# A change to a kernel

A Trainium2 kernel in Tile. Each change is traced through the code before it is run; then its result is given, and at the end why.

## The inputs

From the reference program:

~~~python
D_MODEL = 1024
BATCH = 1
SEQ = 256
DEPTH = 4
DEC_BATCH = 8
DEC_SEQ = 1
PAST_LEN = 2048
PAGE_SIZE = 128
N_MIXERS = 3
N_A = (DEPTH + 2) // 3
N_B = (DEPTH + 1) // 3
N_C = DEPTH // 3
CONV_A_W = 3
POOL_WINDOWS = (2, 4, 8, 16)
N_POOL_GROUPS = len(POOL_WINDOWS)
POOL_GROUP = D_MODEL // N_POOL_GROUPS
POOL_HIST = max(POOL_WINDOWS) - 1
CONV_C_W = 31
C_INNER = D_MODEL
MLP_HIDDEN = 4 * D_MODEL
EPS = 1e-6
kernel_name = "hybrid_conv_pool_conformer_decoder_step"
_first_inputs = setup_inputs
_narrow_inputs = setup_inputs
~~~

The reference program's inputs, by name, type and shape:

~~~text
x_prompt: float32 [1, 256, 1024]
x_sample: float32 [8, 1, 1024]
state_conv_a: float32 [2, 8, 2, 1024]
state_pool: float32 [1, 8, 15, 1024]
state_conv_c: float32 [1, 8, 30, 1024]
norm_mix_g: float32 [4, 1024]
norm_mlp_g: float32 [4, 1024]
norm_final_g: float32 [1024]
a_w_in: float32 [2, 1024, 3072]
a_conv_w: float32 [2, 3, 1024]
a_w_out: float32 [2, 1024, 1024]
b_w_group: float32 [1, 4, 256, 256]
b_scale: float32 [1, 1024]
c_w_pw1: float32 [1, 1024, 2048]
c_b_pw1: float32 [1, 2048]
c_conv_w: float32 [1, 31, 1024]
c_conv_b: float32 [1, 1024]
c_ln_g: float32 [1, 1024]
c_ln_b: float32 [1, 1024]
c_w_pw2: float32 [1, 1024, 1024]
c_b_pw2: float32 [1, 1024]
mlp_w1: float32 [4, 1024, 4096]
mlp_w2: float32 [4, 4096, 1024]
~~~

## The kernel

This version passes the check below.

~~~python
from contextlib import ExitStack
import concourse.bass as bass
import concourse.tile as tile
from concourse import mybir
from concourse._compat import with_exitstack
from concourse.masks import make_identity
F32 = mybir.dt.float32
F32R = mybir.dt.float32r
AF = mybir.ActivationFunctionType
ALU = mybir.AluOpType
D = 1024
NB = D // 128
SEQ = 256
DB = 8
T = SEQ + DB
EPS = 1e-6
HID = 4096
RING = 5
STAGE = 3
@with_exitstack
def decoder_trunk(ctx: ExitStack, tc: tile.TileContext, i, o):
    nc = tc.nc
    P = 128
    const = ctx.enter_context(tc.tile_pool(name="const", bufs=1))
    wst = ctx.enter_context(tc.tile_pool(name="wst", bufs=STAGE))
    wsp = ctx.enter_context(tc.tile_pool(name="wsp", bufs=RING))
    act = ctx.enter_context(tc.tile_pool(name="act", bufs=1))
    tmp = ctx.enter_context(tc.tile_pool(name="tmp", bufs=2))
    io = ctx.enter_context(tc.tile_pool(name="io", bufs=2))
    pmm = ctx.enter_context(tc.tile_pool(name="pmm", bufs=6, space=bass.MemoryType.PSUM))
    pst = ctx.enter_context(tc.tile_pool(name="pst", bufs=1, space=bass.MemoryType.PSUM))
    ptp = ctx.enter_context(tc.tile_pool(name="ptp", bufs=1, space=bass.MemoryType.PSUM))
    ctx.enter_context(tc.manual_schedule())
    ident = const.tile([P, P], F32, name="ident")
    ones = const.tile([P, P], F32, name="ones")
    def unit(w, r0, c0):
        return w[r0:r0 + 1024, c0:c0 + 256].rearrange("(k p) c -> p k c", p=P)
    units = []
    def mixer_units(layer):
        kind = layer % 3
        if kind == 0:
            w, wo = i["a_w_in"][layer // 3], i["a_w_out"][layer // 3]
            for j in range(4):
                for part in (1, 2, 0):
                    units.append(unit(w, 0, part * D + j * 256))
            for j in range(4):
                units.append(unit(wo, 0, j * 256))
        elif kind == 1:
            units.append(i["b_w_group"][0].rearrange("g (k p) e -> p (g k) e", p=P))
        else:
            for j in range(4):
                for part in (1, 0):
                    units.append(unit(i["c_w_pw1"][0], 0, part * D + j * 256))
            for j in range(4):
                units.append(unit(i["c_w_pw2"][0], 0, j * 256))
    def mlp_units(layer):
        for h in range(2):
            for j in range(8):
                units.append(unit(i["mlp_w1"][layer], 0, h * 2048 + j * 256))
            for j in range(4):
                for g in range(2):
                    units.append(unit(i["mlp_w2"][layer], h * 2048 + g * 1024, j * 256))
    for layer in range(4):
        mixer_units(layer)
        mlp_units(layer)
    staged = {}
    split = {}
    background = []
    nxt_load = [0]
    nxt_split = [0]
    taken = [0]
    lo_engine = [nc.vector]
    def load_to(n):
        while nxt_load[0] < min(n, len(units)):
            u = nxt_load[0]
            t = wst.tile([P, 8, 256], F32, tag="wst", name="wst")
            if u == 0:
                nc.sync.dma_start(out=t[:, 0:4], in_=units[u][:, 0:4])
                load_xin(1)
                nc.sync.dma_start(out=t[:, 4:8], in_=units[u][:, 4:8])
            else:
                nc.sync.dma_start(out=t, in_=units[u])
            staged[u] = t
            nxt_load[0] += 1
    def split_to(n):
        while nxt_split[0] < min(n, len(units)):
            u = nxt_split[0]
            nxt_split[0] += 1
            background.extend((u, k) for k in range(0, 8, 2))
    def piece(u, k):
        if k == 0:
            load_to(u + STAGE)
            split[u] = (
                wsp.tile([P, 8, 256], F32R, tag="whi", name="whi"),
                wsp.tile([P, 8, 256], F32R, tag="wlo", name="wlo"),
            )
        st, (hi, lo) = staged[u], split[u]
        nc.scalar.copy(hi[:, k:k + 2], st[:, k:k + 2])
        lo_engine[0].tensor_tensor(
            out=lo[:, k:k + 2], in0=st[:, k:k + 2], in1=hi[:, k:k + 2].bitcast(F32), op=ALU.subtract
        )
        if k == 6:
            staged.pop(u)
    def pump(n):
        n += min(n, max(0, len(background) - 4))
        for _ in range(min(n, len(background))):
            piece(*background.pop(0))
    def next_unit(begun=False):
        u = taken[0]
        taken[0] += 1
        while background and background[0][0] <= u and not begun:
            piece(*background.pop(0))
        split.pop(u - 1, None)
        return split[u]
    def done_units():
        split_to(taken[0] + RING)
    tails = []
    def tick():
        while tails:
            tails.pop(0)()
    later = []
    def run_later(n):
        for _ in range(min(n, len(later))):
            later.pop(0)()
    def mm(ps, w, c, k, xh, xl, n, first, last):
        hi, lo = w
        s = slice(c * P, (c + 1) * P)
        nc.tensor.matmul(ps[:, :n], hi[:, k, s], xh[:, :n], start=first, stop=False)
        nc.tensor.matmul(ps[:, :n], hi[:, k, s], xl[:, :n], start=False, stop=False)
        nc.tensor.matmul(ps[:, :n], lo[:, k, s], xh[:, :n], start=False, stop=last)
    def psum():
        return pmm.tile([P, 512], F32, tag="mm", name="mm")
    nc.gpsimd.memset(ones, 1.0)
    make_identity(nc, ident)
    xin = wsp.tile([P, 2, D], F32, tag="whi", name="xin")
    early = wsp.tile([P, 2, D], F32, tag="wlo", name="early")
    xs, sta = early[:DB, 0], early[:32, 1]
    vrows = io.tile([P, 5, P], F32, tag="io", name="vrows")
    pv = const.tile([P, 424], F32, name="pv")
    def load_xin(h):
        s = slice(h * 512, (h + 1) * 512)
        nc.sync.dma_start(out=xin[:, :, s], in_=i["x_prompt"][0, :, s].rearrange("(b p) d -> p b d", p=P))
    def load_vec(slot, r0, v):
        nc.sync.dma_start(out=vrows[r0:r0 + v.shape[0], slot, :], in_=v)
    def rows(ap):
        return ap.rearrange("l (k p) -> (l k) p", p=P)
    load_xin(0)
    nc.sync.dma_start(out=vrows[0:32, 0, :], in_=rows(i["norm_mix_g"]))
    nc.sync.dma_start(out=xs, in_=i["x_sample"].rearrange("b l d -> (b l) d"))
    load_to(2)
    cw = i["c_conv_w"][0].rearrange("t (k p) -> (t k) p", p=P)
    load_vec(1, 0, i["a_conv_w"].rearrange("l t (k p) -> (l t k) p", p=P))
    load_vec(1, 48, rows(i["norm_mlp_g"]))
    load_vec(1, 80, i["norm_final_g"].rearrange("(k p) -> k p", p=P))
    load_vec(1, 88, rows(i["b_scale"]))
    for r0, name in ((0, "c_b_pw1"), (16, "c_conv_b"), (24, "c_ln_g"), (32, "c_ln_b"), (40, "c_b_pw2")):
        load_vec(2, r0, rows(i[name]))
    load_vec(3, 0, cw[0:128])
    load_vec(4, 0, cw[128:248])
    nc.sync.dma_start(out=sta, in_=i["state_conv_a"].rearrange("l b t d -> (l b t) d"))
    V0 = {"mix": 0, "acw": 32, "mlp": 80, "fin": 112, "bsc": 120, "bpw1": 128, "cb": 144, "lng": 152, "lnb": 160,
          "bpw2": 168, "ccw": 176}
    def col(name, k):
        c = V0[name] + k
        return pv[:, c:c + 1]
    def vectors(slots):
        for slot, n, c0 in slots:
            ps = psum()
            nc.tensor.transpose(ps[:, 0:n], vrows[0:n, slot, :], ident[:n, :n])
            nc.vector.tensor_copy(out=pv[:, c0:c0 + n], in_=ps[:, 0:n])
    xall = act.tile([P, NB, T], F32, name="xall")
    x = [xall[:, k, :] for k in range(NB)]
    xh = [act.tile([P, T + DB], F32R, name=f"xh{k}") for k in range(NB)]
    xl = [act.tile([P, T + DB], F32R, name=f"xl{k}") for k in range(NB)]
    acc = act.tile([P, T], F32, name="acc")
    r = act.tile([P, T], F32, name="r")
    r2 = act.tile([P, T], F32, name="r2")
    def split_x(src, g, h, l):
        if g is None:
            nc.scalar.copy(h, src)
            tails.append(
                lambda: nc.vector.tensor_tensor(out=l, in0=src, in1=h.bitcast(F32), op=ALU.subtract)
            )
        else:
            nc.scalar.activation(h, src, AF.Copy, scale=g)
            tails.append(
                lambda: nc.vector.scalar_tensor_tensor(
                    out=l, in0=src, scalar=g, in1=h.bitcast(F32), op0=ALU.mult, op1=ALU.subtract
                )
            )
    def add_square(k):
        if k == 0:
            nc.scalar.activation(acc, x[k], AF.Square)
        else:
            sq = tmp.tile([P, T], F32, tag="sq", name="sq")
            nc.scalar.activation(sq, x[k], AF.Square)
            nc.gpsimd.tensor_tensor(out=acc, in0=acc, in1=sq, op=ALU.add)
    def x_ready(k, g):
        split_x(x[k], g(k), xh[k][:, :T], xl[k][:, :T])
        add_square(k)
    def rsqrt(v, s, out):
        nc.scalar.activation(s, v, AF.Sqrt)
        nc.vector.reciprocal(out, s)
        nc.vector.tensor_tensor(out=s, in0=out, in1=out, op=ALU.mult)
        nc.vector.scalar_tensor_tensor(out=s, in0=s, scalar=-0.5, in1=v, op0=ALU.mult, op1=ALU.mult)
        nc.vector.scalar_tensor_tensor(out=out, in0=s, scalar=1.5, in1=out, op0=ALU.add, op1=ALU.mult)
    def mean(out, sums):
        nc.vector.tensor_scalar(out=out, in0=sums, scalar1=1.0 / D, scalar2=EPS, op0=ALU.mult, op1=ALU.add)
    def root_tiles(n):
        return (
            tmp.tile([P, n], F32, tag="rv", name="rv", bufs=1),
            tmp.tile([P, n], F32, tag="rs", name="rs", bufs=1),
        )
    def stat_chain():
        ss = pst.tile([P, T], F32, tag="st", name="st")
        nc.tensor.matmul(ss, ones, acc, start=True, stop=True)
        v, s = root_tiles(T)
        mean(v, ss)
        rsqrt(v, s, r)
    def opening_unit(uh, ul, parts=None):
        w = next_unit(parts is not None)
        pss = [psum(), psum()]
        for k in range(NB):
            if parts:
                parts(k)
            elif k == NB - 1:
                tick()
            for c in range(2):
                mm(pss[c], w, c, k, uh[k], ul[k], T, k == 0, k == NB - 1)
        done_units()
        return pss
    def behind(evac, c, ps, flush=False):
        run_later(1)
        rest = evac(c, ps)
        if flush:
            rest()
            tick()
            pump(2)
        else:
            pump(2)
            tick()
            rest()
    def blocks(uh, ul, evac, flush=False):
        w = next_unit()
        for c in range(2):
            ps = psum()
            for k in range(NB):
                mm(ps, w, c, k, uh[k], ul[k], T, k == 0, k == NB - 1)
            if c == 1:
                done_units()
            behind(evac, c, ps, flush and c == 1)
    def opened(pss, evac):
        for c in range(2):
            behind(evac, c, pss[c])
    def wave(n, uh, ul, before):
        ws = [next_unit() for _ in range(n)]
        pss = [psum() for _ in range(2 * n)]
        for k in range(NB):
            before(k)
            for j, ps in enumerate(pss):
                mm(ps, ws[j // 2], j % 2, k, uh[k], ul[k], T, k == 0, k == NB - 1)
        done_units()
        return pss
    def load_x(k):
        ps = psum()
        s = slice(k * P, (k + 1) * P)
        nc.tensor.transpose(ps[:, 0:128], xin[:, 0, s], ident)
        nc.tensor.transpose(ps[:, 128:256], xin[:, 1, s], ident)
        nc.tensor.transpose(ps[:, 256:264], xs[:, s], ident[:DB, :DB])
        nc.vector.tensor_copy(out=x[k], in_=ps[:, :T])
        tick()
        g = col("mix", k)
        nc.scalar.activation(xh[k][:, :T], ps[:, :T], AF.Copy, scale=g)
        tails.append(
            lambda: nc.vector.scalar_tensor_tensor(
                out=xl[k][:, :T], in0=x[k], scalar=g, in1=xh[k][:, :T].bitcast(F32), op0=ALU.mult, op1=ALU.subtract
            )
        )
    apre = [const.tile([P, NB, DB], F32, name=f"apre{l}") for l in range(2)]
    cpre = const.tile([P, NB, DB], F32, name="cpre")
    held = {}
    def prepare_a():
        st = sta
        ps = psum()
        for k in range(NB):
            nc.tensor.transpose(ps[:, k * 32:(k + 1) * 32], st[:, k * P:(k + 1) * P], ident[:32, :32])
        sa = tmp.tile([P, NB, 2, DB, 2], F32, tag="sa", name="sa", bufs=1)
        nc.vector.tensor_copy(out=sa.rearrange("p k l b t -> p (k l b t)"), in_=ps[:, :256])
        for l in range(2):
            part = tmp.tile([P, NB, DB], F32, tag="sp", name="sp", bufs=1)
            for t, dst in ((0, part), (1, apre[l])):
                c0 = V0["acw"] + (l * 3 + t) * 8
                wt = pv[:, c0:c0 + 8].rearrange("p (k o) -> p k o", o=1).to_broadcast([P, NB, DB])
                nc.gpsimd.tensor_tensor(out=dst, in0=sa[:, :, l, :, t], in1=wt, op=ALU.mult)
            nc.gpsimd.tensor_tensor(out=apre[l], in0=apre[l], in1=part, op=ALU.add)
    def selector(name, n, skip, width):
        t = const.tile([n * width, n], F32, name=name)
        nc.gpsimd.memset(t, 1.0)
        nc.gpsimd.affine_select(
            out=t, in_=t, compare_op=ALU.is_ge, fill=0.0, base=-skip, pattern=[[-width, n]], channel_multiplier=1
        )
        nc.gpsimd.affine_select(
            out=t, in_=t, compare_op=ALU.is_ge, fill=0.0, base=width - 1, pattern=[[width, n]], channel_multiplier=-1
        )
        return t
    band = {}
    def pool_bands():
        edge = const.tile([P, 15], F32, name="edge")
        nc.gpsimd.memset(edge, 1.0)
        nc.gpsimd.affine_select(
            out=edge, in_=edge, compare_op=ALU.is_ge, fill=0.0, base=0, pattern=[[1, 15]], channel_multiplier=-1
        )
        count = const.tile([P, 15], F32, name="count")
        for c in range(15):
            nc.gpsimd.affine_select(
                out=edge[:, c:c + 1], in_=edge[:, c:c + 1], compare_op=ALU.not_equal, fill=-float(c), base=-c,
                pattern=[[0, 1]], channel_multiplier=1,
            )
            nc.gpsimd.memset(count[:, c:c + 1], 1.0 / (c + 1.0))
        band["count"] = count
        for g in range(4):
            win = 2 << g
            t = tmp.tile([P, 272], F32, tag="sa", name="bnd", bufs=1)
            full = t[:, 128:272]
            nc.gpsimd.memset(full, 1.0 / win)
            nc.gpsimd.affine_select(
                out=full, in_=full, compare_op=ALU.is_ge, fill=0.0, base=0, pattern=[[1, 144]], channel_multiplier=-1
            )
            nc.gpsimd.affine_select(
                out=full, in_=full, compare_op=ALU.is_ge, fill=0.0, base=win - 1, pattern=[[-1, 144]],
                channel_multiplier=1,
            )
            nc.gpsimd.tensor_tensor(out=t[:, 128:256], in0=t[:, 128:256], in1=ident, op=ALU.subtract)
            nc.gpsimd.tensor_copy(out=t[:, 0:128], in_=t[:, 128:256])
            nc.gpsimd.tensor_copy(out=t[:, 0:win - 1], in_=edge[:, 0:win - 1])
            band[g] = act.tile([P, 272], F32R, tag=f"gs{g}", name=f"band{g}")
            nc.scalar.copy(band[g], t)
            few = const.tile([16, DB], F32, name=f"few{g}")
            nc.gpsimd.memset(few, 0.0)
            for base, value in ((0, 1.0 / win - 1.0), (-8, 1.0 / win)):
                nc.gpsimd.affine_select(
                    out=few, in_=few, compare_op=ALU.not_equal, fill=value, base=base, pattern=[[-1, DB]],
                    channel_multiplier=1,
                )
            band["few", g] = const.tile([16, DB], F32R, name=f"fewr{g}")
            nc.scalar.copy(band["few", g], few)
    def load_b():
        held["b"] = io.tile([120, D], F32, tag="io", name="stb")
        nc.sync.dma_start(out=held["b"], in_=i["state_pool"][0].rearrange("b t d -> (b t) d"))
        held["sel"] = [selector(f"selb{g}", DB, 16 - (2 << g), 15) for g in range(4)]
    def prepare_b():
        st, sel = held.pop("b"), held.pop("sel")
        ps = psum()
        for k in range(NB):
            nc.tensor.matmul(ps[:, k * DB:(k + 1) * DB], st[:, k * P:(k + 1) * P], sel[k // 2], start=True, stop=True)
        bpre = tmp.tile([P, NB, DB], F32, tag="sp", name="bpre", bufs=1)
        nc.vector.tensor_copy(out=bpre.rearrange("p k b -> p (k b)"), in_=ps[:, :64])
        for k in range(NB):
            split_x(bpre[:, k, :], None, xh[k][:, T:], xl[k][:, T:])
        tick()
    def load_c(h):
        if h == 0:
            held["w"] = io.tile([120, D], F32, tag="io", name="wrow")
            for b in range(4):
                nc.sync.dma_start(out=held["w"][30 * b:30 * b + 30, :], in_=i["c_conv_w"][0, 0:30, :])
            held["sel"] = selector("selc", 4, 0, 30)
        st = io.tile([120, D], F32, tag="io", name="stc")
        nc.sync.dma_start(out=st, in_=i["state_conv_c"][0, 4 * h:4 * h + 4].rearrange("b t d -> (b t) d"))
        held["c"] = st
    def prepare_c(h):
        st = held.pop("c")
        nc.gpsimd.tensor_tensor(out=st, in0=st, in1=held["w"], op=ALU.mult)
        def sums():
            ps = psum()
            for k in range(NB):
                nc.tensor.matmul(
                    ps[:, k * 4:(k + 1) * 4], st[:, k * P:(k + 1) * P], held["sel"], start=True, stop=True
                )
            nc.vector.tensor_copy(
                out=cpre[:, :, 4 * h:4 * h + 4], in_=ps[:, :32].rearrange("p (k b) -> p k b", k=NB)
            )
        later.append(sums)
    class RowsOut:
        def __init__(self, finish, scale=None):
            self.finish, self.scale = finish, scale
        def put(self, k, src):
            if k == 0:
                self.t = io.tile([P, D], F32, tag="io", name="rows")
            if k % 4 == 0:
                self.ps = ptp.tile([P, 512], F32, tag="tp", name="tp")
            c = (k % 4) * P
            nc.tensor.transpose(self.ps[:, c:c + P], src, ident)
            if k % 4 == 3:
                dst = self.t[:, (k - 3) * P:(k + 1) * P]
                if self.scale is None:
                    nc.scalar.copy(dst, self.ps)
                else:
                    nc.scalar.activation(dst, self.ps, AF.Copy, scale=self.scale)
            if k == NB - 1:
                self.finish(self.t)
    def add_x(k, ps, ready, bias=None):
        if bias is None:
            nc.vector.tensor_tensor(out=x[k], in0=ps[:, :T], in1=x[k], op=ALU.add)
        else:
            nc.vector.scalar_tensor_tensor(
                out=x[k], in0=ps[:, :T], scalar=bias, in1=x[k], op0=ALU.add, op1=ALU.add
            )
        return lambda: ready(k)
    def hidden(n):
        return (
            [act.tile([P, T], F32R, tag=f"uh{m}", name=f"uh{m}") for m in range(n)],
            [act.tile([P, T], F32R, tag=f"ul{m}", name=f"ul{m}") for m in range(n)],
        )
    def mixer_a(l, ready, parts=None, extra=None):
        uh, ul = hidden(NB)
        def finish(t):
            nc.gpsimd.dma_start(out=o["new_conv_a_prompt"][l, 0], in_=t[118:120, :])
            nc.gpsimd.dma_start(out=o["new_conv_a_sample"][l, :, 1, :], in_=t[120:128, :])
        out_rows = RowsOut(finish)
        cs, zs, chs = {}, {}, {}
        def evac_c(e, ps):
            t1 = tmp.tile([P, T], F32, tag="t1", name="t1")
            nc.vector.tensor_tensor(out=t1, in0=ps[:, :T], in1=r2, op=ALU.mult)
            cs[e] = t1
            return lambda: None
        def evac_h(e, ps):
            ch = tmp.tile([P, 2 + T], F32, tag="ch", name="ch", bufs=3)
            nc.gpsimd.memset(ch[:, 0:2], 0.0)
            nc.vector.tensor_tensor(out=ch[:, 2:2 + T], in0=ps[:, :T], in1=cs.pop(e), op=ALU.mult)
            z = tmp.tile([P, T], F32, tag="z", name="z")
            def more():
                for t in (1, 0):
                    nc.vector.scalar_tensor_tensor(
                        out=z[:, :SEQ], in0=ch[:, t:t + SEQ], scalar=col("acw", (l * 3 + t) * 8 + e),
                        in1=z[:, :SEQ], op0=ALU.mult, op1=ALU.add,
                    )
                nc.gpsimd.tensor_tensor(out=z[:, SEQ:], in0=z[:, SEQ:], in1=apre[l][:, e, :], op=ALU.add)
                nc.gpsimd.tensor_tensor(out=z, in0=z, in1=r, op=ALU.mult)
            def rest():
                nc.scalar.activation(z, ch[:, 2:2 + T], AF.Copy, scale=col("acw", (l * 3 + 2) * 8 + e))
                tails.append(more)
            zs[e] = z
            chs[e] = ch
            return rest
        def evac_b(e, ps):
            later.append(lambda ch=chs.pop(e): out_rows.put(e, ch[:, 2 + T - P:2 + T]))
            u = tmp.tile([P, T], F32, tag="u", name="u")
            nc.vector.tensor_tensor(out=u, in0=ps[:, :T], in1=zs.pop(e), op=ALU.mult)
            return lambda: split_x(u, None, uh[e], ul[e])
        for j in range(4):
            for part in (evac_c, evac_h, evac_b):
                ev = lambda c, ps: part(2 * j + c, ps)
                if j == 0 and part is evac_c:
                    pss = opening_unit(xh, xl, parts)
                    if extra:
                        extra()
                    stat_chain()
                    nc.vector.tensor_tensor(out=r2, in0=r, in1=r, op=ALU.mult)
                    opened(pss, ev)
                else:
                    blocks(xh, xl, ev, j == 3 and part is evac_b)
        pss = opening_unit(uh, ul)
        opened(pss, lambda c, ps: add_x(c, ps, ready))
        for j in range(1, 4):
            blocks(uh, ul, lambda c, ps: add_x(2 * j + c, ps, ready), j == 3)
    def mixer_b(g_mix, ready):
        wh, wl = next_unit()
        spans = [(0, 128), (128, 128), (T - DB, 16)]
        y, yh, yl = {}, {}, {}
        def products(h):
            for b, (c0, n) in enumerate(spans):
                ps = y[h, b] = psum()
                for g in (2 * h, 2 * h + 1):
                    dst = ps[:n, (g % 2) * 256:(g % 2) * 256 + 256]
                    for k in (2 * g, 2 * g + 1):
                        a, al = xh[k][:, c0:c0 + n], xl[k][:, c0:c0 + n]
                        nc.tensor.matmul(dst, a, wh[:, k], start=k == 2 * g, stop=False)
                        nc.tensor.matmul(dst, a, wl[:, k], start=False, stop=False)
                        nc.tensor.matmul(dst, al, wh[:, k], start=False, stop=k == 2 * g + 1)
        ss = pst.tile([P, T], F32, tag="st", name="st")
        rb = const.tile([P, 4], F32, name="rb")
        v, s = root_tiles(4)
        nc.gpsimd.memset(v, 1.0)
        products(0)
        for c, (c0, n) in enumerate([(0, 128), (128, 128), (T - 128, 128), (T - DB, DB)]):
            nc.tensor.matmul(ss[:n, c:c + 1], acc[:, c0:c0 + n], ones[:, 0:1], start=True, stop=True)
        tick()
        mean(v[:, 0:3], ss[:, 0:3])
        mean(v[:DB, 3:4], ss[:DB, 3:4])
        rsqrt(v, s, rb)
        products(1)
        done_units()
        keep = []
        for k in range(NB):
            t = act.tile([P, P], F32, tag=f"u{'hl'[k % 2]}{12 + k // 2}", name=f"keep{k}")
            nc.gpsimd.tensor_tensor(out=t, in0=x[k][:, T - P:T], in1=g_mix(k).to_broadcast([P, P]), op=ALU.mult)
            keep.append(t)
        def rows_split(g):
            for b, (c0, n) in enumerate(spans):
                src = y[g // 2, b][:n, (g % 2) * 256:(g % 2) * 256 + 256]
                scale = rb[:n, (0, 1, 3)[b]:(0, 1, 3)[b] + 1]
                h = yh[g, b] = act.tile([P, 256], F32R, tag=f"uh{3 * g + b}", name=f"yh{3 * g + b}")[:n]
                l = yl[g, b] = act.tile([P, 256], F32R, tag=f"ul{3 * g + b}", name=f"yl{3 * g + b}")[:n]
                nc.scalar.activation(h, src, AF.Copy, scale=scale)
                nc.vector.scalar_tensor_tensor(
                    out=l, in0=src, scalar=scale, in1=h.bitcast(F32), op0=ALU.mult, op1=ALU.subtract
                )
        pooled = {}
        def pool(e):
            g, c = divmod(e, 2)
            ps = pooled[e] = psum()
            s = slice(c * P, (c + 1) * P)
            m = band[g]
            groups = (
                [(ps[:, 0:128], 0, m[:, 0:128])],
                [(ps[:, 128:256], 1, m[:, 128:256]), (ps[:, 128:144], 0, m[:, 256:272])],
                [(ps[:, 256:264], 2, band["few", g])],
            )
            for group in groups:
                steps = [(dst, y_[g, b][:, s], rhs) for dst, b, rhs in group for y_ in (yh, yl)]
                for n, (dst, lhs, rhs) in enumerate(steps):
                    nc.tensor.matmul(dst, lhs, rhs, start=n == 0, stop=n == len(steps) - 1)
        def put(e):
            ps = pooled.pop(e)
            n = (2 << (e // 2)) - 1
            nc.vector.tensor_tensor(out=ps[:, 0:n], in0=ps[:, 0:n], in1=band["count"][:, 0:n], op=ALU.mult)
            nc.vector.scalar_tensor_tensor(
                out=x[e], in0=ps[:, :T], scalar=col("bsc", e), in1=x[e], op0=ALU.mult, op1=ALU.add
            )
            tick()
            ready(e)
        rows_split(0)
        rows_split(1)
        pool(0)
        pool(1)
        put(0)
        rows_split(2)
        put(1)
        pool(2)
        pool(3)
        rows_split(3)
        for e in (2, 3):
            put(e)
            pool(e + 2)
        for e in (4, 5):
            put(e)
            pool(e + 2)
        def finish(t):
            nc.gpsimd.dma_start(out=o["new_pool_prompt"][0, 0], in_=t[105:120, :])
            nc.gpsimd.dma_start(out=o["new_pool_sample"][0, :, 14, :], in_=t[120:128, :])
        out_rows = RowsOut(finish, rb[:, 2:3])
        def before(k):
            if k in (1, 2):
                put(k + 5)
            if k == 3:
                tick()
            if k > 3:
                out_rows.put(2 * k - 8, keep[2 * k - 8])
                out_rows.put(2 * k - 7, keep[2 * k - 7])
        return wave(2, xh, xl, before)
    PE0 = 5
    wd = {}
    def prepare_taps():
        taps = pv[:, V0["ccw"]:V0["ccw"] + 248].rearrange("p (t e) -> p t e", e=8)[:, :, PE0:]
        wd["h"] = const.tile([P, 31, NB - PE0], F32R, name="wdh")
        wd["l"] = const.tile([P, 31, NB - PE0], F32, name="wdl")
        nc.scalar.copy(wd["h"], taps)
        nc.vector.tensor_tensor(out=wd["l"], in0=taps, in1=wd["h"].bitcast(F32), op=ALU.subtract)
        bias = pv[:, V0["cb"]:V0["cb"] + 8].rearrange("p (k o) -> p k o", o=1).to_broadcast([P, NB, DB])
        nc.gpsimd.tensor_tensor(out=cpre, in0=cpre, in1=bias, op=ALU.add)
    def mixer_c(ready):
        lo_engine[0] = nc.gpsimd
        def finish(t):
            nc.gpsimd.dma_start(out=o["new_conv_c_prompt"][0, 0], in_=t[90:120, :])
            nc.gpsimd.dma_start(out=o["new_conv_c_sample"][0, :, 29, :], in_=t[120:128, :])
        out_rows = RowsOut(finish)
        dt = [act.tile([P, T], F32, tag=f"uh{NB + e}", name=f"d{e}") for e in range(NB)]
        gb = [act.tile([P, 30 + T], F32, tag=f"ul{NB + e}", name=f"gb{e}") for e in range(NB)]
        zs = const.tile([P, NB, DB], F32, name="zs")
        zb, gh, gl, sg = {}, {}, {}, {}
        todo = {}
        last = [None]
        def z(e):
            return zb[e // 2][:, (e % 2) * SEQ:(e % 2 + 1) * SEQ] if e < PE0 else zb[e][:, :SEQ]
        def do_taps(n, even=False):
            for _ in range(n):
                free = [e for e in todo if todo[e]]
                if not free:
                    return
                others = [e for e in free if e != last[0]] or free
                e = max(others, key=lambda e: len(todo[e])) if even else min(others)
                last[0] = e
                t = todo[e].pop(0)
                nc.vector.scalar_tensor_tensor(
                    out=z(e), in0=gb[e][:, t:t + SEQ], scalar=col("ccw", t * 8 + e), in1=z(e),
                    op0=ALU.mult, op1=ALU.add,
                )
        diags, made = {}, [0]
        taps = [(e, t) for e in range(PE0, NB) for t in range(31)]
        def make_diag():
            n = made[0]
            if n == len(taps):
                return
            made[0] += 1
            e, t = taps[n]
            d = act.tile([P, 2, P], F32R, tag=f"u{'hl'[n % 2]}{n // 2 % 8}", name=f"diag{n}")
            nc.scalar.activation(d[:, 0], ident, AF.Copy, scale=wd["h"][:, t, e - PE0:e - PE0 + 1].bitcast(F32))
            low = wd["l"][:, t, e - PE0:e - PE0 + 1]
            if n % 3 == 2:
                nc.scalar.activation(d[:, 1], ident, AF.Copy, scale=low)
            else:
                nc.gpsimd.tensor_tensor(out=d[:, 1], in0=ident, in1=low.to_broadcast([P, P]), op=ALU.mult)
            diags[e, t] = d
        def sample_sum(e):
            t1 = tmp.tile([P, DB], F32, tag="zs", name="zs1")
            nc.gpsimd.tensor_tensor(
                out=t1, in0=gb[e][:, 30 + SEQ:], in1=col("ccw", 30 * 8 + e).to_broadcast([P, DB]), op=ALU.mult
            )
            nc.gpsimd.tensor_tensor(out=zs[:, e, :], in0=t1, in1=cpre[:, e, :], op=ALU.add)
        def evac_g(e, ps):
            t1 = tmp.tile([P, T], F32, tag="t1", name="t1")
            nc.vector.tensor_tensor(out=t1, in0=ps[:, :T], in1=r, op=ALU.mult)
            sg[e] = tmp.tile([P, T], F32, tag="u", name="u")
            do_taps(6)
            return lambda: nc.scalar.activation(sg[e], t1, AF.Sigmoid, bias=col("bpw1", 8 + e))
        def evac_a(e, ps):
            t1 = tmp.tile([P, T], F32, tag="t1", name="t1")
            nc.vector.tensor_tensor(out=t1, in0=ps[:, :T], in1=r, op=ALU.mult)
            nc.gpsimd.memset(gb[e][:, 0:30], 0.0)
            nc.vector.scalar_tensor_tensor(
                out=gb[e][:, 30:], in0=t1, scalar=col("bpw1", e), in1=sg.pop(e), op0=ALU.add, op1=ALU.mult
            )
            later.append(lambda: out_rows.put(e, gb[e][:, 30 + T - P:]))
            def rest():
                if e < PE0:
                    if e % 2 == 0:
                        zb[e // 2] = psum()
                    nc.scalar.activation(
                        z(e), gb[e][:, 30:30 + SEQ], AF.Identity, scale=col("ccw", 30 * 8 + e), bias=col("cb", e)
                    )
                    todo[e] = list(range(30))
                else:
                    gh[e] = act.tile([P, 30 + SEQ], F32R, tag=f"gs{2 * (e - PE0)}", name=f"gh{e}")
                    gl[e] = act.tile([P, 30 + SEQ], F32R, tag=f"gs{2 * (e - PE0) + 1}", name=f"gl{e}")
                    nc.scalar.copy(gh[e], gb[e][:, :30 + SEQ])
                    tails.append(
                        lambda: nc.vector.tensor_tensor(
                            out=gl[e], in0=gb[e][:, :30 + SEQ], in1=gh[e].bitcast(F32), op=ALU.subtract
                        )
                    )
                    for _ in range(4):
                        make_diag()
                sample_sum(e)
                do_taps(5)
            return rest
        for j in range(4):
            for part in (evac_g, evac_a):
                ev = lambda c, ps: part(2 * j + c, ps)
                if j == 0 and part is evac_g:
                    pss = opening_unit(xh, xl)
                    stat_chain()
                    opened(pss, ev)
                else:
                    blocks(xh, xl, ev)
        tick()
        def conv_step(e, t):
            if t == 0:
                zb[e] = psum()
            while (e, t) not in diags:
                make_diag()
            ps, d = zb[e], diags.pop((e, t))
            a, al = gh[e][:, t:t + SEQ], gl[e][:, t:t + SEQ]
            nc.tensor.matmul(ps[:, :SEQ], d[:, 0], a, start=t == 0, stop=False)
            nc.tensor.matmul(ps[:, :SEQ], d[:, 0], al, start=False, stop=False)
            nc.tensor.matmul(ps[:, :SEQ], d[:, 1], a, start=False, stop=t == 30)
            make_diag()
        mu = tmp.tile([P, T], F32, tag="mu", name="mu", bufs=1)
        some = 2
        def first_mean():
            ss = pst.tile([P, T], F32, tag="st", name="st")
            for e in range(some):
                nc.scalar.copy(dt[e][:, :SEQ], z(e))
                nc.gpsimd.tensor_copy(out=dt[e][:, SEQ:], in_=zs[:, e, :])
                nc.tensor.matmul(ss, ones, dt[e], start=e == 0, stop=e == some - 1)
            return ss
        sums = {}
        def apart(e, n):
            if e < PE0:
                nc.vector.tensor_tensor(out=dt[e][:, :SEQ], in0=z(e), in1=mu[:, :SEQ], op=ALU.subtract)
            else:
                nc.vector.scalar_tensor_tensor(
                    out=dt[e][:, :SEQ], in0=z(e), scalar=col("cb", e), in1=mu[:, :SEQ], op0=ALU.add, op1=ALU.subtract
                )
            nc.gpsimd.tensor_tensor(out=dt[e][:, SEQ:], in0=zs[:, e, :], in1=mu[:, SEQ:], op=ALU.subtract)
            sq = tmp.tile([P, T], F32, tag="sq", name="sq")
            nc.scalar.activation(sq, dt[e], AF.Square)
            if n == 0:
                sums["d"] = ptp.tile([P, 512], F32, tag="tp", name="tp")
                sums["q"] = pst.tile([P, T], F32, tag="st", name="st")
            nc.tensor.matmul(sums["d"][:, :T], ones, dt[e], start=n == 0, stop=n == NB - 1)
            nc.tensor.matmul(sums["q"], ones, sq, start=n == 0, stop=n == NB - 1)
        total, done, found = sum(len(v) for v in todo.values()), 0, None
        aparts = 0
        for n, (e, t) in enumerate(taps):
            conv_step(e, t)
            if n % 8 == 0:
                pump(1)
                run_later(1)
            want = total * (n + 1) // len(taps)
            do_taps(want - done, not (todo[0] or todo[1]))
            done = want
            if found is None:
                if n >= 30 and not (todo[0] or todo[1]):
                    found, ss = n, first_mean()
            elif n == found + 8:
                nc.vector.tensor_scalar_mul(mu, ss, 1.0 / (P * some))
            elif n in (found + 14, found + 20):
                apart(aparts, aparts)
                aparts += 1
        run_later(NB)
        for n, e in enumerate((5, 6, 2, 3, 4, 7)):
            apart(e, n + 2)
        pump(len(background))
        lo_engine[0] = nc.vector
        v, s = root_tiles(T)
        rz = tmp.tile([P, T], F32, tag="rz", name="rz", bufs=1)
        m2 = tmp.tile([P, T], F32, tag="sq", name="m2")
        nc.vector.tensor_scalar_mul(mu, sums["d"][:, :T], 1.0 / D)
        nc.scalar.activation(m2, sums["d"][:, :T], AF.Square, scale=1.0 / D)
        mean(v, sums["q"])
        nc.vector.tensor_tensor(out=v, in0=v, in1=m2, op=ALU.subtract)
        rsqrt(v, s, rz)
        for e in range(NB):
            nc.gpsimd.tensor_tensor(out=dt[e], in0=dt[e], in1=mu, op=ALU.subtract)
        uh, ul = hidden(NB)
        st = {}
        def normed(e):
            nc.vector.tensor_tensor(out=dt[e], in0=dt[e], in1=rz, op=ALU.mult)
            s = tmp.tile([P, T], F32, tag="sgm", name="sgm", bufs=3)
            nc.scalar.activation(s, dt[e], AF.Sigmoid, scale=col("lng", e), bias=col("lnb", e))
            nc.scalar.activation(dt[e], dt[e], AF.Identity, scale=col("lng", e), bias=col("lnb", e))
            st[e] = s
        def gated(e):
            s = st.pop(e)
            nc.vector.tensor_tensor(out=dt[e], in0=dt[e], in1=s, op=ALU.mult)
            split_x(dt[e], None, uh[e], ul[e])
        def before(k):
            if k == 0:
                normed(0)
                normed(1)
                gated(0)
            if k + 2 < NB:
                normed(k + 2)
            tick()
            if k + 1 < NB:
                gated(k + 1)
        pss = wave(3, uh, ul, before)
        for e, ps in enumerate(pss):
            behind(lambda c, ps: add_x(c, ps, ready, col("bpw2", c)), e, ps)
        blocks(uh, ul, lambda c, ps: add_x(6 + c, ps, ready, col("bpw2", 6 + c)), True)
    def mlp(ready, tasks={}, opening=None):
        for h in range(2):
            uh, ul = hidden(2 * NB)
            def evac(m, ps):
                t1 = tmp.tile([P, T], F32, tag="t1", name="t1")
                nc.vector.scalar_tensor_tensor(
                    out=t1, in0=ps[:, :T], scalar=0.0, in1=r, op0=ALU.max, op1=ALU.mult
                )
                def rest():
                    u = tmp.tile([P, T], F32, tag="u", name="u")
                    nc.scalar.activation(u, t1, AF.Square)
                    split_x(u, None, uh[m], ul[m])
                return rest
            j = 0
            while j < 8:
                for task in tasks.get((h, j), ()):
                    task()
                if h == 0 and j == 0:
                    pss = opening or opening_unit(xh, xl)
                    stat_chain()
                    for m, ps in enumerate(pss):
                        behind(evac, m, ps)
                    j += len(pss) // 2
                else:
                    blocks(xh, xl, lambda c, ps: evac(2 * j + c, ps))
                    j += 1
            def summed(e, ps):
                if h == 1:
                    return add_x(e, ps, ready)
                nc.vector.tensor_tensor(out=x[e], in0=ps[:, :T], in1=x[e], op=ALU.add)
                return lambda: None
            for j in range(4):
                ps2 = [psum(), psum()]
                for g in range(2):
                    w = next_unit()
                    for c in range(2):
                        for k in range(NB):
                            kk = g * NB + k
                            mm(ps2[c], w, c, k, uh[kk], ul[kk], T, kk == 0, kk == 15)
                        if c == 1:
                            done_units()
                        if g == 0:
                            behind(lambda c, ps: lambda: None, c, None)
                        else:
                            behind(summed, 2 * j + c, ps2[c], h == 1 and j == 3 and c == 1)
    def gains(name, layer):
        return lambda k: x_ready(k, lambda e: col(name, layer * 8 + e))
    warm = psum()
    for n in range(7):
        nc.tensor.matmul(warm[:, 0:128], ones, ones, start=True, stop=True)
    vectors([(0, 32, 0)])
    for k in range(4):
        load_x(k)
    tick()
    for n in range(3):
        nc.tensor.matmul(warm[:, 0:128], ones, ones, start=True, stop=True)
    split_to(RING)
    for n in range(2):
        piece(*background.pop(0))
    def first_parts(k):
        if k in (2, 3):
            load_x(2 * k)
            load_x(2 * k + 1)
            tick()
            piece(*background.pop(0))
    def pass_states():
        nc.gpsimd.dma_start(out=o["new_conv_a_sample"][:, :, 0, :], in_=i["state_conv_a"][:, :, 1, :])
        nc.gpsimd.dma_start(out=o["new_pool_sample"][0, :, 0:14, :], in_=i["state_pool"][0, :, 1:15, :])
        nc.gpsimd.dma_start(out=o["new_conv_c_sample"][0, :, 0:29, :], in_=i["state_conv_c"][0, :, 1:30, :])
    def after_first():
        for n in range(4):
            piece(*background.pop(0))
        for k in range(NB):
            add_square(k)
        vectors([(1, 96, 32), (2, 48, 128), (3, 128, 176), (4, 120, 304)])
        prepare_a()
    mixer_a(0, gains("mlp", 0), first_parts, after_first)
    mlp(gains("mix", 1), {(0, 1): [pass_states], (0, 2): [load_b, pool_bands], (1, 4): [prepare_b]})
    opening = mixer_b(lambda k: col("mix", 8 + k), gains("mlp", 1))
    mlp(
        gains("mix", 2),
        {(1, 0): [lambda: load_c(0)], (1, 3): [lambda: prepare_c(0)], (1, 5): [lambda: load_c(1)],
         (1, 7): [lambda: prepare_c(1), lambda: later.append(prepare_taps)]},
        opening,
    )
    mixer_c(gains("mlp", 2))
    mlp(gains("mix", 3))
    mixer_a(1, gains("mlp", 3))
    starts = [0, 128, T - P]
    back, ys = {}, []
    def to_rows(k):
        h, c = divmod(k, 4)
        if k == 0:
            ys.extend(io.tile([P, D], F32, tag="io", name=f"ys{b}") for b in range(2))
            ys.append(wst.tile([P, 2, D], F32, tag="wst", name="ys2")[:, 0])
        for b, c0 in enumerate(starts):
            if c == 0:
                back[h, b] = psum()
            nc.tensor.transpose(back[h, b][:, c * P:(c + 1) * P], x[k][:, c0:c0 + P], ident)
            if k == 3:
                nc.scalar.copy(ys[b][:, 0:512], back[h, b])
    def last_ready(k):
        add_square(k)
        nc.scalar.activation(x[k], x[k], AF.Copy, scale=col("fin", k))
        later.append(lambda: to_rows(k))
    mlp(last_ready)
    ss = pst.tile([P, T], F32, tag="st", name="st")
    for b, c0 in enumerate(starts):
        nc.tensor.matmul(ss[:, b:b + 1], acc[:, c0:c0 + P], ones[:, 0:1], start=True, stop=True)
    run_later(NB)
    rt = tmp.tile([P, 3], F32, tag="rt", name="rt", bufs=1)
    v, s = root_tiles(3)
    mean(v, ss[:, 0:3])
    rsqrt(v, s, rt)
    for b in range(3):
        scale = rt[:, b:b + 1]
        nc.vector.tensor_scalar_mul(ys[b][:, 0:512], ys[b][:, 0:512], scale)
        nc.scalar.activation(ys[b][:, 512:1024], back[1, b], AF.Copy, scale=scale)
        if b < 2:
            nc.sync.dma_start(out=o["y_prompt"][0, b * P:(b + 1) * P], in_=ys[b])
        else:
            nc.scalar.dma_start(out=o["y_sample"].rearrange("b l d -> (b l) d"), in_=ys[b][120:128, :])
_INS = ['x_prompt', 'x_sample', 'state_conv_a', 'state_pool', 'state_conv_c', 'norm_mix_g', 'norm_mlp_g',
        'norm_final_g', 'a_w_in', 'a_conv_w', 'a_w_out', 'b_w_group', 'b_scale', 'c_w_pw1', 'c_b_pw1', 'c_conv_w',
        'c_conv_b', 'c_ln_g', 'c_ln_b', 'c_w_pw2', 'c_b_pw2', 'mlp_w1', 'mlp_w2']
_OUTS = [('y_prompt', (1, 256, 1024)), ('y_sample', (8, 1, 1024)), ('new_conv_a_prompt', (2, 1, 2, 1024)),
         ('new_conv_a_sample', (2, 8, 2, 1024)), ('new_pool_prompt', (1, 1, 15, 1024)),
         ('new_pool_sample', (1, 8, 15, 1024)), ('new_conv_c_prompt', (1, 1, 30, 1024)),
         ('new_conv_c_sample', (1, 8, 30, 1024))]
def kernel(**inputs):
    import numpy as _np
    import concourse.bacc as _bacc
    import concourse.tile as _tile
    from concourse import mybir as _mybir
    from concourse.bass_utils import run_bass_kernel_spmd as _run
    nc = _bacc.Bacc("TRN2", target_bir_lowering=False, num_devices=1)
    arrays, ins, outs = {}, {}, {}
    for name in _INS:
        a = _np.ascontiguousarray(inputs[name])
        arrays[f"in_{name}_dram"] = a
        ins[name] = nc.dram_tensor(f"in_{name}_dram", a.shape, _mybir.dt.from_np(a.dtype), kind="ExternalInput").ap()
    for name, shape in _OUTS:
        outs[name] = nc.dram_tensor(f"out_{name}_dram", shape, _mybir.dt.float32, kind="ExternalOutput").ap()
    with _tile.TileContext(nc) as tc:
        decoder_trunk(tc, ins, outs)
    r = _run(nc, [arrays], core_ids=[0])
    return tuple(r.results[0][f"out_{name}_dram"] for name, _ in _OUTS)
~~~

## The check

Each version is built for the chip and then run in the instruction-level simulator with its race detector on. The run must end, and the outputs must be finite and agree with the reference within bounds. A version can fail by a data race, a semaphore race, a deadlock, NaN or inf, wrong values, a read of memory that it has not written, or a refusal by the build. The simulator fills memory that was never written with NaN and refuses most reads of bytes that still belong to an earlier tile. Tile gives a tile its slot at its first write; tiles of one tag take their slots in the order in which the code first writes them, while other ready work may be reordered; a deadlock over slots is found when the kernel is built.

## Change 1, to the kernel above

~~~diff
--- before.py
+++ after.py
@@ -119,6 +119,7 @@
         while tails:
             tails.pop(0)()
     later = []
+    lag = [0]
     def run_later(n):
         for _ in range(min(n, len(later))):
             later.pop(0)()
@@ -230,7 +231,8 @@
         done_units()
         return pss
     def behind(evac, c, ps, flush=False):
-        run_later(1)
+        if len(later) > lag[0]:
+            run_later(1)
         rest = evac(c, ps)
         if flush:
             rest()
@@ -574,7 +576,9 @@
             nc.gpsimd.dma_start(out=o["new_conv_c_prompt"][0, 0], in_=t[90:120, :])
             nc.gpsimd.dma_start(out=o["new_conv_c_sample"][0, :, 29, :], in_=t[120:128, :])
         out_rows = RowsOut(finish)
-        dt = [act.tile([P, T], F32, tag=f"uh{NB + e}", name=f"d{e}") for e in range(NB)]
+        run_later(len(later))
+        lag[0] = 3
+        dt = {}
         gb = [act.tile([P, 30 + T], F32, tag=f"ul{NB + e}", name=f"gb{e}") for e in range(NB)]
         zs = const.tile([P, NB, DB], F32, name="zs")
         zb, gh, gl, sg = {}, {}, {}, {}
@@ -588,7 +592,7 @@
                 if not free:
                     return
                 others = [e for e in free if e != last[0]] or free
-                e = max(others, key=lambda e: len(todo[e])) if even else min(others)
+                e = max(others, key=lambda e: len(todo[e])) if even and last[0] == 2 else min(others)
                 last[0] = e
                 t = todo[e].pop(0)
                 nc.vector.scalar_tensor_tensor(
@@ -597,13 +601,18 @@
                 )
         diags, made = {}, [0]
         taps = [(e, t) for e in range(PE0, NB) for t in range(31)]
+        def diag_tag(n):
+            if n < NB:
+                return f"uh{NB + n}"
+            n -= NB
+            return f"u{'hl'[n % 2]}{n // 2 % 8}"
         def make_diag():
             n = made[0]
             if n == len(taps):
                 return
             made[0] += 1
             e, t = taps[n]
-            d = act.tile([P, 2, P], F32R, tag=f"u{'hl'[n % 2]}{n // 2 % 8}", name=f"diag{n}")
+            d = act.tile([P, 2, P], F32R, tag=diag_tag(n), name=f"diag{n}")
             nc.scalar.activation(d[:, 0], ident, AF.Copy, scale=wd["h"][:, t, e - PE0:e - PE0 + 1].bitcast(F32))
             low = wd["l"][:, t, e - PE0:e - PE0 + 1]
             if n % 3 == 2:
@@ -648,7 +657,8 @@
                             out=gl[e], in0=gb[e][:, :30 + SEQ], in1=gh[e].bitcast(F32), op=ALU.subtract
                         )
                     )
-                    for _ in range(4):
+                if e > 0:
+                    for _ in range(4 if e < 4 else 3):
                         make_diag()
                 sample_sum(e)
                 do_taps(5)
@@ -673,10 +683,13 @@
             nc.tensor.matmul(ps[:, :SEQ], d[:, 0], a, start=t == 0, stop=False)
             nc.tensor.matmul(ps[:, :SEQ], d[:, 0], al, start=False, stop=False)
             nc.tensor.matmul(ps[:, :SEQ], d[:, 1], a, start=False, stop=t == 30)
-            make_diag()
+            if made[0] - 16 <= (e - PE0) * 31 + t:
+                make_diag()
         mu = tmp.tile([P, T], F32, tag="mu", name="mu", bufs=1)
         some = 2
         def first_mean():
+            for e in range(NB):
+                dt[e] = act.tile([P, T], F32, tag=f"uh{NB + e}", name=f"d{e}")
             ss = pst.tile([P, T], F32, tag="st", name="st")
             for e in range(some):
                 nc.scalar.copy(dt[e][:, :SEQ], z(e))
@@ -699,7 +712,7 @@
                 sums["q"] = pst.tile([P, T], F32, tag="st", name="st")
             nc.tensor.matmul(sums["d"][:, :T], ones, dt[e], start=n == 0, stop=n == NB - 1)
             nc.tensor.matmul(sums["q"], ones, sq, start=n == 0, stop=n == NB - 1)
-        total, done, found = sum(len(v) for v in todo.values()), 0, None
+        total, done = sum(len(v) for v in todo.values()), 0
         aparts = 0
         for n, (e, t) in enumerate(taps):
             conv_step(e, t)
@@ -709,19 +722,20 @@
             want = total * (n + 1) // len(taps)
             do_taps(want - done, not (todo[0] or todo[1]))
             done = want
-            if found is None:
-                if n >= 30 and not (todo[0] or todo[1]):
-                    found, ss = n, first_mean()
-            elif n == found + 8:
+            if n == 34:
+                ss = first_mean()
+            if n == 42:
                 nc.vector.tensor_scalar_mul(mu, ss, 1.0 / (P * some))
-            elif n in (found + 14, found + 20):
-                apart(aparts, aparts)
-                aparts += 1
+            for at, e in ((48, 0), (52, 1), (58, 5), (72, 6), (80, 2)):
+                if n == at:
+                    apart(e, aparts)
+                    aparts += 1
         run_later(NB)
-        for n, e in enumerate((5, 6, 2, 3, 4, 7)):
-            apart(e, n + 2)
+        for n, e in enumerate((3, 4, 7)):
+            apart(e, n + aparts)
         pump(len(background))
         lo_engine[0] = nc.vector
+        lag[0] = 0
         v, s = root_tiles(T)
         rz = tmp.tile([P, T], F32, tag="rz", name="rz", bufs=1)
         m2 = tmp.tile([P, T], F32, tag="sq", name="m2")
~~~

### Trace

1. The hunks in order.
   - `lag = [0]` is new host state.
   - `behind` runs one `later` entry only if `len(later) > lag[0]`.
   - `mixer_c` drains `later`, sets `lag[0] = 3`, and makes `dt` an empty dict.
   - `do_taps` takes the longest list only when `even and last[0] == 2`.
   - `diag_tag` puts diags 0..7 in tags uh8..uh15 and later ones in the 16 tags uh0..7/ul0..7.
   - `rest` makes 4 diags for e=1..3 and 3 for e=4..7, where it made 4 for e>=5.
   - `conv_step` makes a diag conditionally.
   - `first_mean` creates the `dt` tiles (uh8..15).
   - The mean is taken at n=34, mu at n=42, and `apart` runs at 48, 52, 58, 72, 80, then for 3, 4, 7.
   - `lag[0] = 0` follows the loop.

2. Does draining `later` run something too early or too late? Tasks at (1,7) of the preceding mlp append `sums` and then `prepare_taps`. That block calls `behind` twice with lag 0, and 16 more calls follow. Both entries have run, so `later` is empty on entry to `mixer_c`, and `wd["h"]`, `wd["l"]` and `cpre` are written before any `make_diag` or `sample_sum`.

3. Lagged puts: do they collide with `sums["d"]`, which takes the only `tp` slot? The `behind` order is g0 g1 a0 a1 g2 g3 a2 a3 g4 g5 a4 a5 g6 g7 a6 a7. Lengths after each: a0 1, a1 2, a2 3, a3 4. Then g4 runs put 0 (3), a4 gives 4, a5 runs put 1 and appends (4), g6 runs put 2 (3), a6 gives 4, a7 runs put 3 and appends (4). Puts 4..7 remain.
   - `if n % 8 == 0` with `run_later(1)` runs them at n=0, 8, 16, 24. Put 7 copies `self.ps` out at n=24.
   - `sums["d"]` is first written at n=48. The order closes it.
   - The source `gb[e][:, 30 + T - P:]` is written in `evac_a` before its put and never rewritten. e is a function argument, so late binding does not bite.
   - The `rows` tile takes an `io` slot. `wrow` and `stc` had their last readers in the previous mlp.

4. Diag slots. Calls in `rest`: 3×4 + 4×3 = 24, equal to 8 + 16 tags, each used once. Diags 0..7 use uh8..15, 8 uses uh0, 9 uses ul0, and 23 uses ul7. Do these hold live tiles? Their earlier holders are the mlp hidden tiles, last read by w2 matmuls earlier in code. `gb` sits in ul8..15, which `diag_tag` never names. A diag is 2·128·4 = 1024 bytes against the 1056-byte tiles already in those tags, so nothing grows.
   - Conv, n=0: made is 24, 24−16=8 <= 0 is false. The first make is at n=8: diag 24, (24−8)%16=0, tag uh0. Its holder, diag 8, was popped and its matmuls issued just above.
   - n=9: made 25, 9 <= 9, diag 25 in ul0, formerly diag 9.
   - n=76: made 92, 76 <= 76, diag 92; (92−8)%16=4, tag uh2, formerly diag 76. After that `n == len(taps)` returns.
   - Every diag exists before its step, so the `while` makes nothing. No first write waits on a reader still to be issued.

5. Does `dt` now clash with diags 0..7 in uh8..15? Those diags are read at n=0..7. `dt` tiles are created at n=34 and written there or in `apart`. Order per tag is mlp tile, diag, dt, so the waits point backward. Uses of `dt` lie only in `first_mean`, `apart`, `normed`, `gated` and the mu subtraction, all after creation.

6. Are z(0) and z(1) finished by n=34? Tap counts left, walking `min(others)`:
   - a0: 25. a1: (23, 27). g2, g3: (17, 21). a2: (14, 19). a3: (12, 16).
   - g4, g5: (6, 10). a4: (3, 8). a5: (1, 5), last 1.
   - g6: takes 0, 1, 2, 1, 2, 1, giving 0:0, 1:2, 2:28. g7: takes 2, 1, 2, 1, 2, 3, giving 1:0, 2:25, 3:29.
   - a6: 2:22, 3:27. a7: 2:20, 3:24, last 3.
   So 0 and 1 are empty before conv starts, and total = 20+24+30 = 74. Fixed n=34 is safe for both the mean and the aparts at 48 and 52.

7. Is z(2) finished by `apart(2)` at n=80? If not, dt[2] would miss taps. `even` is true throughout. With last=3, `min([2,4])` gives 2. With last=2, the longest of 3 and 4 is taken. After that `min(others)` returns 2 again. Channel 2 therefore takes steps 1, 3, ..., 39, its 20 taps. Step 39 is reached when 74·(n+1)//93 >= 39: n+1=49 gives 38, n+1=50 gives 39, so n=49. That precedes 80. By n=92 want is 74, so 3 and 4 are empty before their aparts.

8. Conv channels: 5 ends at n=30 and is read at 58; 6 ends at 61 and is read at 72; 7 ends at 92 and is read after the loop. Indices: aparts runs 0..4, then 5, 6, 7, so start falls at 0 and stop at NB−1=7, all eight channels exactly once: 0, 1, 5, 6, 2, 3, 4, 7.

9. PSUM. Can the six `mm` slots run out? zb[0], zb[1], zb[2] are held from evac on; zb[5] joins at n=0, zb[6] at 31, zb[7] at 62. zb[0] ends at 52 and zb[5] at 58, so the peak is 5. `wave(3)` asks for six only after every apart is issued. The `st` slot: `ss` from n=34 is last read at 42, and `sums["q"]` begins at 48.
   - Accumulation groups stay open in `tp` and `st` from n=48 while zb[6] and zb[7] accumulate. The Trainium skill's PSUM page confines a first matmul's clearing to its own bank, and these are separate banks.
   - In zb[1], `apart(2)` reads while taps write z(3). Both are VectorE, whose queue that page calls strict FIFO, and the columns are disjoint.

10. Operands are unchanged in kind: ScalarE or GpSimd write F32R diags in SBUF, and GpSimd receives no PSUM operand. `mu` is written at 42 before its first read at 48. mu is only a shift corrected later through `sums["d"]`, so moving it leaves the normalisation intact.

11. Lag goes back to 0 before the final `behind` calls of `mixer_c`, so later `out_rows` and `to_rows` entries drain at the original rate.

12. Weighing: no fault was found. The riskiest new access is `apart(2)` at n=80 reading z(2) amid taps. The `last[0] == 2` rule closes it, finishing that channel at n=49. Next is diag 24 reusing uh0, closed by `made[0] - 16 <= ...`. The forecast is a pass.

Verdict before the run: it passes the check (chance of passing: 90 in 100).

### Result

The version passed the check.

## Why change 1 passed

A near version deadlocked:

~~~text
DeadlockException: Deadlock detected!
Tile wst_8312 (needed by I-8313, InstDMACopy from kernel.py::82) is waiting for a slot of tag 'wst' (without tag= or offset=, a tile's tag is its name) of pool 'wst' (bufs=3); all of that tag's slots are held by wst_7288, wst_7381, wst_8297.
Tile diag51_7611 (needed by I-7612, InstActivation from kernel.py::616) is waiting for a slot of tag 'ul5' of pool 'act' (bufs=1); all of that tag's slots are held by diag35_7497.
If the tiles on a line above must be live at the same time, raise bufs= for their tag or give some of them another tag.
  line 917, in kernel: with _tile.TileContext(nc) as tc:
~~~

From that version to this one:

~~~diff
--- before.py
+++ after.py
@@ -684,5 +684,6 @@
             nc.tensor.matmul(ps[:, :SEQ], d[:, 0], al, start=False, stop=False)
             nc.tensor.matmul(ps[:, :SEQ], d[:, 1], a, start=False, stop=t == 30)
-            make_diag()
+            if made[0] - 16 <= (e - PE0) * 31 + t:
+                make_diag()
         mu = tmp.tile([P, T], F32, tag="mu", name="mu", bufs=1)
         some = 2
~~~

The place most likely to break is the reuse of a diag slot. Before the convolution, 24 diags are made. From n=8 on, diag n+16 takes the one slot of diag n, and diag n is last read by the matmuls of step n.

In the near version `make_diag()` ran after every step, so step n made diag 24+n, which needs the slot of diag 8+n. Diag 51 is made after step 27 and needs tag ul5 from diag 35, exactly as the message says. Diag 35 is read at step 35. On TensorE, the `first_mean` matmuls issued at n=34 stand before that step. They read `dt`, which `nc.scalar.copy` writes, and in code order that copy stands behind diag 51's activation on ScalarE. The cycle is closed. Diag 50 waits only for step 34, which precedes `first_mean`; this fits diag 51 being the first to stick. That the loop runs through `first_mean` is likely, since the message names only the slots. The stuck `wst` load likely follows, since the weight copies that free its slots also queue on ScalarE.

`if made[0] - 16 <= (e - PE0) * 31 + t:` makes diag m only once step m−16 is issued, so no first write waits for a later reader. The rule comes from the code and the message.

The trace in hindsight. The forecast was right. Step 4 decided it: diag 24 waits until n=8 (24−16=8), diag 92 until n=76, and each slot's last reader is already issued. Recounted, the tags agree: diags 8 and 24 in uh0, 76 and 92 in uh2. Step 6's tap counts (74 left) and step 7's n=49 also hold. Step 4 did not follow what an early diag would block, the copies and matmuls of `first_mean`; step 12 ranked this reuse second, behind `apart(2)`. The pass settles for the checker the doubts on the lagged puts and the `mm` slots. A chip run is not run.

To carry over. When a change moves tiles made ahead into single-slot tags, check that each tile is first written only after the last reader of the slot's holder is issued. Where it is not, look for work on the reader's queue that itself needs the writer's engine.
